# A change to a kernel

A Trainium2 kernel in raw Bass. Each change is traced through the code before it is run; then its result is given, and at the end why.

## The inputs

From the reference program:

~~~python
D_MODEL = 1024
BATCH = 1
SEQ = 1024
DEPTH = 1
DEC_BATCH = 8
DEC_SEQ = 1
PAST_LEN = 2048
PAGE_SIZE = 128
HEAD_DIM = 64
N_HEADS_SB = 8
SB_WIDTH = N_HEADS_SB * HEAD_DIM
SB_BLOCK = 128
SB_BIAS_INIT = -6.0
DIL_CONFIGS = ((128, 1), (512, 4), (2048, 16))
N_DIL_GROUPS = len(DIL_CONFIGS)
HEADS_PER_GROUP = 4
DIL_GROUP_WIDTH = HEADS_PER_GROUP * HEAD_DIM
DIL_WIDTH = N_DIL_GROUPS * DIL_GROUP_WIDTH
IN_SPLITS = (SB_WIDTH,) * 3 + (DIL_WIDTH,) * 3 + (D_MODEL,) * 2
IN_WIDTH = sum(IN_SPLITS)
ROPE_THETA = 10000.0
RMS_EPS = 1e-6
N_EXPERTS = 64
N_EXPERT_GROUPS = 8
TOPK_GROUPS = 4
TOP_K = 8
D_EXPERT = 256
D_SHARED = 256
ROUTED_SCALE = 2.5
MOE_BLOCK_PROMPT = 128
MOE_BLOCK_SAMPLE = 8
kernel_name = 'hybrid_stickbreak_dilated_moe_step'
F32 = jnp.float32
_drawn_inputs = setup_inputs
def setup_inputs(seed: int = 0) -> dict:
    key = jax.random.key(seed)
    ks = iter(jax.random.split(key, 32))
    def nrm(shape, scale=1.0):
        return jax.random.normal(next(ks), shape, jnp.float32) * scale
    def gain(shape):
        return 1.0 + nrm(shape, 0.02)
    n_pages = PAST_LEN // PAGE_SIZE
    n_used = DEC_BATCH * n_pages
    n_pool = n_used + max(1, n_used // 4)
    inp = {}
    inp['x_prompt'] = nrm((BATCH, SEQ, D_MODEL))
    inp['x_sample'] = nrm((DEC_BATCH, DEC_SEQ, D_MODEL))
    inp['cache_sb_kv'] = nrm((DEPTH, n_pool, PAGE_SIZE, 2, N_HEADS_SB, HEAD_DIM))
    inp['page_table'] = jax.random.permutation(next(ks), n_pool)[:n_used].reshape(DEC_BATCH, n_pages).astype(jnp.int32)
    for g, (win, _) in enumerate(DIL_CONFIGS):
        inp['cache_win%d_kv' % g] = nrm((DEPTH, DEC_BATCH, min(win, PAST_LEN), 2, HEADS_PER_GROUP, HEAD_DIM))
    inp['norm1_g'] = gain((DEPTH, D_MODEL))
    inp['w_in'] = nrm((DEPTH, D_MODEL, IN_WIDTH), D_MODEL ** -0.5)
    inp['qn_g'] = gain((DEPTH, HEAD_DIM))
    inp['kn_g'] = gain((DEPTH, HEAD_DIM))
    inp['sb_bias'] = SB_BIAS_INIT + nrm((DEPTH, N_HEADS_SB), 0.1)
    inp['w_br_a'] = nrm((DEPTH, SB_WIDTH, D_MODEL), SB_WIDTH ** -0.5)
    inp['w_br_b'] = nrm((DEPTH, DIL_GROUP_WIDTH, D_MODEL), DIL_GROUP_WIDTH ** -0.5)
    inp['w_out'] = nrm((DEPTH, D_MODEL, D_MODEL), D_MODEL ** -0.5)
    inp['norm2_g'] = gain((DEPTH, D_MODEL))
    inp['w_router'] = nrm((DEPTH, D_MODEL, N_EXPERTS), D_MODEL ** -0.5)
    inp['router_bias'] = nrm((DEPTH, N_EXPERTS), 0.01)
    inp['w_e_gate'] = nrm((DEPTH, N_EXPERTS, D_MODEL, D_EXPERT), D_MODEL ** -0.5)
    inp['w_e_up'] = nrm((DEPTH, N_EXPERTS, D_MODEL, D_EXPERT), D_MODEL ** -0.5)
    inp['w_e_down'] = nrm((DEPTH, N_EXPERTS, D_EXPERT, D_MODEL), D_EXPERT ** -0.5)
    inp['w_s_gate'] = nrm((DEPTH, D_MODEL, D_SHARED), D_MODEL ** -0.5)
    inp['w_s_up'] = nrm((DEPTH, D_MODEL, D_SHARED), D_MODEL ** -0.5)
    inp['w_s_down'] = nrm((DEPTH, D_SHARED, D_MODEL), D_SHARED ** -0.5)
    return inp
def setup_inputs(seed=0):
    import zlib
    import numpy as np
    out = dict(_drawn_inputs(seed))
    spreads = {}
    factors = {'qn_g': 3.554, 'kn_g': 3.178}
    for name, (base, spread) in spreads.items():
        noise = np.random.default_rng([zlib.crc32(name.encode()), seed]).standard_normal(out[name].shape)
        drawn = base * np.exp(spread * noise) if base else spread * noise
        out[name] = __import__('jax').numpy.asarray(drawn.astype(out[name].dtype))
    for name, factor in factors.items():
        out[name] = (out[name] * factor).astype(out[name].dtype)
    return out
~~~

## The kernel

This version passes the check below. Parts that the changes do not touch are left out, as marked.

~~~python
import math
from contextlib import ExitStack
import numpy as np
import concourse.bass as bass
from concourse import mybir
ALU = mybir.AluOpType
ACT = mybir.ActivationFunctionType
F32 = mybir.dt.float32
F32R = mybir.dt.float32r
I32 = mybir.dt.int32
AX_X = mybir.AxisListType.X
P = 128
D = 1024
S = 1024
NS = 8
# ... lines 16 to 19 left out
NPAGES = PAST // PAGE
HD = 64
SBH = 8
SBW = SBH * HD
# ... lines 24 to 48 left out
def gate_loads(nc, a, sc):
# ... lines 50 to 52 left out
    return dict(w_in=w_in, h_in=h_in, br_in=br_in)
# ... lines 54 to 70 left out
    at = GATE_W0 + (c + 1) * KC * P if c < OUT_EARLY else c * D
# ... lines 72 to 75 left out
def plan_projection():
    items = []
    for n in ORDER:
        width = 512 if n < 7 else 256
        for t in range(NT):
            items.append(dict(n=n, t=t, w=width, normed=3 <= n <= 5,
# ... lines 82 to 87 left out
def build(nc, a, o):
# ... lines 89 to 93 left out
    scratch = dict(
# ... lines 95 to 102 left out
        sz=dram("sz_scratch", [P, NS * NPAGES * SBH]),
# ... lines 104 to 106 left out
    with ExitStack() as ctx:
        sb = lambda name, shape, dt=F32: ctx.enter_context(nc.sbuf_tensor(name, shape, dt))
        held = []
        def semaphore(name):
            held.append(nc.alloc_semaphore(name=name))
            return held[-1]
        scratch["semaphore"] = semaphore
        scratch["gate"] = gate_loads(nc, a, scratch)
        ident = sb("ident", [P, P])
        expert_row = sb("expert_row", [1, NBLK + 1], I32)
        slot_info = sb("slot_info", [P, NBLK, 4], I32)
        with ExitStack() as attention:
            turned = attention.enter_context(nc.sbuf_tensor("turned", [P, 20, S], F32))
# ... lines 120 to 125 stand in the diff
            nc.clear_and_free_semaphores(held)
            nc.all_engine_barrier()
            phase_gate(nc, a, o, scratch, turned, oT, odT)
            branches.close()
            phase_out_route(nc, a, o, scratch, ident, turned, expert_row, slot_info)
            phase_experts(nc, a, o, scratch, ident, turned, expert_row, slot_info)
def phase_project(nc, a, o, sc, ident, turned):
    (y_prompt, y_sample, sb_prompt, sb_sample, win0_p, win0_s, win1_p, win1_s, win2_p, win2_s) = o
    win_p, win_s = (win0_p, win1_p, win2_p), (win0_s, win1_s, win2_s)
    items = plan_projection()
    NI = len(items)
    NSTAGE = 4
# ... lines 138 to 154 left out
    with ExitStack() as ctx:
        sb = lambda name, shape, dt=F32: ctx.enter_context(nc.sbuf_tensor(name, shape, dt))
        sem = sc["semaphore"]
# ... lines 158 to 165 left out
        s_z = turned[:, 15, :].rearrange("p (s a h) -> p s a h", s=NS, h=SBH)
# ... lines 167 to 186 left out
        pP = ctx.enter_context(nc.psum_tensor("pP", [P, 4, 512], F32))
        pH = ctx.enter_context(nc.psum_tensor("pH", [P, D], F32))
        pT = ctx.enter_context(nc.psum_tensor("pT", [P, 2, 512], F32))
# ... lines 190 to 268 left out
        with nc.Block() as block:
            @block.sync
            def _(sp):
# ... lines 272 to 275 left out
                def load_keys(n):
# ... lines 277 to 279 left out
                    if c == 0:
                        sp.dma_start(q[:, s % 2, :], sc["samp"][s:s + 1, 0:SBW].broadcast_to([P, SBW])).then_inc(q_in[s % 2], 16)
# ... lines 282 to 285 left out
                sp.dma_start(gain[:, :], a["norm1_g"].broadcast_to([P, D])).then_inc(gain_in, 16)
# ... lines 287 to 291 left out
                sp.dma_start(qkgain[:, 0, :], a["qn_g"].broadcast_to([P, HD])).then_inc(rope_in, 16)
                sp.dma_start(qkgain[:, 1, :], a["kn_g"].broadcast_to([P, HD])).then_inc(rope_in, 16)
# ... lines 294 to 302 left out
                for i in range(NI):
# ... lines 304 to 319 left out
                    if i == max(CHUNK_AT) + 1:
                        sp.wait_ge(s_score_ready, NCH)
                        sp.dma_start(sc["sz"], turned[:, 15, :]).then_inc(sz_out, 16)
# ... lines 323 to 348 left out
            def _(act):
# ... lines 350 to 354 left out
                def split_w(u):
# ... lines 356 to 362 left out
                    act.activation(w_hi(u), w_raw(u), ACT.Copy).then_inc(w_hi_ready, 1)
                def square(t):
# ... lines 365 to 368 left out
                    act.activation(rms[:m, t:t + 1], ss[:m, t:t + 1], ACT.Sqrt, scale=1.0 / D, bias=eps[:m, :]).then_inc(rms_ready, 1)
                def take_hT(t):
# ... lines 371 to 375 left out
                    act.activation(rawT(t), pH[:, :].rearrange("p (c t) -> p c t", t=P)[:, :, :m], ACT.Copy).then_inc(raw_ready, 1)
                    act.wait_ge(raw_ready, t + 1)
                    act.activation(hT_hi[:, :, t * P:t * P + m], rawT(t), ACT.Copy).then_inc(hi_ready, 1)
# ... lines 379 to 389 left out
                for i in range(NI + 3):
# ... lines 391 to 396 left out
                    if 0 <= j < NI and items[j]["normed"]:
                        m = rows_of(items[j]["t"])
                        act.wait_ge(sqr_used, n_normed[j + 1])
                        act.activation(hrms[:m, :], hss[:m, :], ACT.Sqrt, scale=1.0 / HD, bias=eps[:m, :]).then_inc(hrms_ready, 1)
# ... lines 401 to 407 left out
                    if i < NI:
# ... lines 409 to 418 left out
                        act.activation(stage[:m, i % NSTAGE, :w], pP[:m, i % 4, :w], ACT.Copy, scale=scale).then_inc(stage_ready, 1)
                    j = i - 3
                    if j >= 0 and items[j]["turned"]:
# ... lines 422 to 428 left out
                        if n < 2:
                            last = act.activation(turned[:, TURN_BASE[n]:TURN_BASE[n] + 4, t * P:(t + 1) * P], flipped, ACT.Copy)
                        else:
                            for pair in range(2):
# ... lines 433 to 436 left out
                                last = act.activation(dst[:, :, :, t * P // step:(t + 1) * P // step], src, ACT.Copy)
                        last.then_inc(turn_copied, 1)
            @block.vector
            def _(dve):
# ... lines 441 to 458 left out
                def norm(i):
# ... lines 460 to 465 left out
                    if n == 4:
                        by_head = lambda ap: ap.rearrange("p (a h d) -> p a h d", a=2, d=HD)
                        table = lambda g: g[:m, :, t, :].unsqueeze(2).broadcast_to([m, 2, 4, HD])
                        half = lambda ap, z: ap.rearrange("p (a h z d) -> p a h z d", a=2, z=2, d=32)[:, :, :, z, :]
                        half_table = lambda g, z: g[:m, :, t, z * 32:(z + 1) * 32].unsqueeze(2).broadcast_to([m, 2, 4, 32])
                    else:
                        b = (n - 3) // 2
                        by_head = lambda ap: ap.rearrange("p (h d) -> p h d", d=HD)
                        table = lambda g: g[:m, b, t, :].unsqueeze(1).broadcast_to([m, 8, HD])
                        half = lambda ap, z: ap.rearrange("p (h z d) -> p h z d", z=2, d=32)[:, :, z, :]
                        half_table = lambda g, z: g[:m, b, t, z * 32:(z + 1) * 32].unsqueeze(1).broadcast_to([m, 8, 32])
# ... lines 477 to 483 left out
                    dve.tensor_tensor(xh, xh, hrs[:m, :].unsqueeze(2).broadcast_to([m, 8, HD]), ALU.mult).then_inc(normed, 1)
# ... lines 485 to 487 left out
                def score_keys(n):
# ... lines 489 to 494 left out
                    dve.tensor_tensor(prod, kbuf[:, n % NKB], q[:, s % 2, :].unsqueeze(1).broadcast_to([P, GP, SBW]),
                                      ALU.mult).then_inc(s_prod_ready, 1)
                    dve.wait_ge(s_prod_ready, n + 1)
                    dve.tensor_reduce(s_z[:, s, c * GP:(c + 1) * GP, :].rearrange("p a h -> p (a h)"),
# ... lines 499 to 506 left out
                def gain_tables():
                    for b in range(2):
                        for z in range(2):
                            own, other = (qkgain[:, b:b + 1, y * 32:(y + 1) * 32].broadcast_to([P, NT, 32]) for y in (z, 1 - z))
# ... lines 511 to 586 left out
def phase_stick(nc, a, o, sc, ident, turned, oT, odT):
# ... lines 588 to 591 left out
    for hp in range(SBH // 2):
        for c in range(S // QC):
            top = (c + 1) * QC // P - 1
            for kb in range(top, -1, -1):
                off = max(0, kb * P - c * QC)
                items.append(dict(hp=hp, c=c, kb=kb, off=off, first=kb == top, last=kb == 0, diag=kb * P >= c * QC,
# ... lines 598 to 608 left out
    HH = SBH // 2
# ... lines 610 to 612 left out
    NM = NT - M0
    PW = GW + 2 * GH
    WEIGH, SHARE, PART = 8, 9, 10
    PARTS = [(t, g) for t in range(NM) for g in range(NG + 2)]
    TURN_M = [(NS - 1) * L + GATHER + 1 + t for t in range(NM)]
    assert PART + len(PARTS) <= TURN_M[0] and TURN_M[-1] < TICKS
    def at(i, step):
        s, rest = divmod(i - step, L)
        return s if rest == 0 and 0 <= s < NS else None
    pool_kv = a["cache_sb_kv"][0].rearrange("n p a h d -> n p a (h d)")
    n_pool = pool_kv.shape[0]
    with ExitStack() as ctx:
# ... lines 625 to 640 stand in the diff
        pages = sb("pages2", [1, NS * NPAGES], I32)
        s_z = sb("s_z", [P, NS, NPAGES, SBH])
        s_low = sb("s_low", [P, NPAGES, SBH])
        s_soft = sb("s_soft", [P, 2, NPAGES + 2, SBH])
        s_span = sb("s_span", [P, 2, NPAGES + NPAGES // 2, SBH])
        s_after = sb("s_after", [P, NPAGES, SBH])
        s_logit = sb("s_logit", [P, NPAGES, SBH])
        s_prob = sb("s_prob", [P, 2, NPAGES, 2, 32])
        own_head = sb("own_head", [P, HH])
        comb = sb("comb_late", [P, NM, NG, PW])
        wg = sb("wg_late", [P, NM, NG, GH])
        wd = sb("wd_late", [P, NM, NG, GH])
        top = sb("top_late", [P, NM, GH])
        den = sb("den_late", [P, NM, GH])
        in_half = sb("in_half", [P, 2])
        s_part = spare[:, :2 * HW].rearrange("p (n d) -> p n d", n=2)
        pZ = ctx.enter_context(nc.psum_tensor("pZ", [P, RZ, 2, QC], F32))
        pO = ctx.enter_context(nc.psum_tensor("pO", [P, QC], F32))
        pS = ctx.enter_context(nc.psum_tensor("pS", [P, 512], F32))
# ... lines 660 to 666 stand in the diff
        exp_ready = sem("p_exp_ready")
        ln_ready = sem("p_ln_ready")
        soft_ready = sem("p_soft_ready")
        soft_masked = sem("p_soft_masked")
# ... lines 671 to 677 stand in the diff
        pv_done = sem("p_pv_done")
        out_copied = sem("p_out_copied")
        pages_in = sem("s_pages2_in")
        z_in = sem("s_z_in")
        vs_in = [sem(f"s_v_in{i}") for i in range(NVB)]
        s_z_ready = sem("s_z_ready")
        s_low_ready = sem("s_low_ready")
        s_exp_ready = sem("s_exp_ready")
        s_ln_ready = sem("s_ln_ready")
        s_soft_ready = sem("s_soft_ready")
        s_zeros_set = sem("s_zeros_set")
        s_span_ready = sem("s_span_ready")
# ... lines 690 to 693 left out
        s_v_used = sem("s_v_used")
        s_out_copied = sem("s_out_copied")
        s_mask_ready = sem("s_mask_ready")
        s_folded = sem("s_folded")
        s_gathered = sem("s_gathered")
        comb_in = sem("m_comb_in")
        weigh_step = sem("m_weigh_step")
        wg_ready = sem("m_wg_ready")
        part_ready = sem("m_part_ready")
        mixed_psum = sem("m_mixed_psum")
        odT_ready = sem("m_odT_ready")
        with nc.Block() as block:
# ... lines 706 to 717 stand in the diff
                    sp.dma_start(comb[:m, t - M0, :, :], sc["od"][:, t * P:t * P + m, :].rearrange("g t n -> t g n")).then_inc(comb_in, 16)
                sp.wait_ge(pages_in, 16)
                for m in range(NS * NPC):
                    if m >= NVB:
                        sp.wait_ge(s_v_used, m - NVB + 1)
                    for j in range(GP):
                        pg = sp.value_load(pages[0:1, m * GP + j:m * GP + j + 1], min_val=0, max_val=n_pool - 1)
                        sp.dma_start(vbuf[:, m % NVB, j, :], pool_kv[bass.ds(pg, 1), :, 1, :].rearrange("n p d -> (n p) d")).then_inc(vs_in[m % NVB], 16)
                gate = sc["gate"]
                h_raw, w_raw, wa, wb = gate_views(turned)
                for m in range(GATE_RING):
                    sp.dma_start(w_raw[:, m], gate_weights(a, m)).then_inc(gate["w_in"][m], 16)
# ... lines 730 to 736 left out
            def _(dve):
                dve.wait_ge(consts_in, 64)
# ... lines 739 to 743 left out
                for i in range(-1, TICKS):
                    j = i - 1
                    if 0 <= j < NI:
# ... lines 747 to 751 left out
                        for par in range(2):
                            last = dve.scalar_tensor_tensor(soft[:, j % R, par, off:], pZ[:, j % RZ, par, off:], bias[:, h + par:h + par + 1],
# ... lines 754 to 769 left out
                    if j < NI:
# ... lines 771 to 774 left out
                        for par in range(2):
                            last = dve.tensor_scalar(low[:, j % R, par, off:], pZ[:, j % RZ, par, off:], bias[:, h + par:h + par + 1], 30.0,
# ... lines 777 to 802 left out
                    if s is not None:
                        z = s_z[:, s, :, :]
                        if s == 0:
                            dve.wait_ge(z_in, 16)
                        dve.tensor_tensor(z, z, bias[:, :].unsqueeze(1).broadcast_to([P, NPAGES, SBH]), ALU.add).then_inc(s_z_ready, 1)
# ... lines 808 to 812 left out
                    if s is not None:
# ... lines 814 to 817 left out
                        dve.tensor_tensor(s_soft[:, s % 2, :NPAGES, :], s_low[:, :, :], s_z[:, s, :, :], ALU.max).then_inc(s_soft_ready, 1)
                    s = at(i, LOGIT)
                    if s is not None:
# ... lines 821 to 823 left out
                        dve.tensor_tensor(s_logit[:, :, :], s_sums.rearrange("p (a h) -> p a h", h=SBH), s_z[:, s, :, :],
                                          ALU.add).then_inc(s_logit_ready, 1)
                    s = at(i, FOLD)
                    if s is not None:
# ... lines 828 to 830 left out
                        dve.tensor_tensor(s_part[:, s % 2, :].rearrange("p (h d) -> p h d", d=HD), s_out.rearrange("p (h d) -> p h d", d=HD),
                                          own_head[:, :].unsqueeze(2).broadcast_to([P, HH, HD]), ALU.mult).then_inc(s_folded, 1)
                dve.wait_ge(s_gathered, NS)
                dve.wait_ge(odT_ready, NM)
                dve.tensor_copy(oT[:, :, S:T], s_cols).then_inc(s_out_copied, 1)
            @block.gpsimd
            def _(pool):
                pool.memset(comb[:, NM - 1], 1.0).then_inc(s_zeros_set, 1)
                pool.memset(s_soft[:, :, NPAGES:, :], 0.0)
                pool.memset(s_span[:, :, NPAGES:, :], 0.0).then_inc(s_zeros_set, 1)
                pool.memset(s_prob[:, :, :, :, :], 0.0).then_inc(s_zeros_set, 1)
                pool.memset(in_half[:, :], 0.0).then_inc(s_zeros_set, 1)
# ... lines 843 to 848 stand in the diff
                        it = items[i]
                        off, prev = it["off"], it["prev"]
                        pool.wait_ge(soft_ready, i + 1)
                        if it["diag"]:
                            d = soft[:, i % R, :, off:off + P]
                            pool.tensor_tensor(d, d, before[:, :].unsqueeze(1).broadcast_to([P, 2, P]), ALU.mult).then_inc(soft_masked, 1)
                            pool.wait_ge(soft_masked, n_diag[i + 1])
                        kk = it["kb"] % 2
                        dst, old, s_ = later[:, kk], later[:, 1 - kk], soft[:, i % R]
                        if i >= 2:
                            pool.wait_ge(later_lo_ready, n_kept[i - 1])
                        last = None
# ... lines 861 to 867 left out
                    if 0 <= j < NI and items[j]["diag"]:
                        pool.wait_ge(prob_ready, j + 1)
                        d = prob[:, j % R, :, items[j]["off"]:items[j]["off"] + P]
                        pool.tensor_tensor(d, d, before[:, :].unsqueeze(1).broadcast_to([P, 2, P]), ALU.mult).then_inc(prob_masked, 1)
                    if 0 <= i - PART < len(PARTS):
# ... lines 873 to 875 left out
                        if g < NG:
                            rows = comb[:, t, g, :GW].rearrange("p (h d) -> p h d", d=HD)
                            pool.tensor_tensor(rows, rows, wg[:, t, g].unsqueeze(2).broadcast_to([P, GH, HD]), ALU.mult).then_inc(part_ready, 1)
# ... lines 879 to 882 left out
                    if s is not None:
                        pool.wait_ge(s_soft_ready, s + 1)
                        page_sp = s_soft[:, s % 2]
                        pool.tensor_tensor(s_span[:, 0, :NPAGES, :], page_sp[:, 1:NPAGES + 1, :], page_sp[:, 2:NPAGES + 2, :], ALU.add).then_inc(s_span_ready, 1)
                        pool.wait_ge(s_span_ready, 3 * s + 1)
                        pool.tensor_tensor(s_span[:, 1, :NPAGES, :], s_span[:, 0, :NPAGES, :], s_span[:, 0, 2:NPAGES + 2, :], ALU.add).then_inc(s_span_ready, 1)
                        pool.wait_ge(s_span_ready, 3 * s + 2)
                        pool.tensor_tensor(s_span[:, 0, :NPAGES, :], s_span[:, 1, :NPAGES, :], s_span[:, 1, 4:NPAGES + 4, :], ALU.add).then_inc(s_span_ready, 1)
                        pool.wait_ge(s_span_ready, 3 * s + 3)
                        if s:
                            pool.wait_ge(s_sums_ready, s)
                            pool.wait_ge(s_after_ready, s)
# ... lines 895 to 904 stand in the diff
                        off, h = items[j]["off"], 2 * items[j]["hp"]
                        act.wait_ge(sums_ready, j + 1)
                        if j >= R:
                            act.wait_ge(pv_done, j - R + 1)
                        for par in range(2):
                            last = act.activation(prob[:, j % R, par, off:], pZ[:, j % RZ, par, off:], ACT.Exp, bias=bias[:, h + par:h + par + 1])
                        last.then_inc(prob_ready, 1)
                    if 0 <= i < NI:
                        off = items[i]["off"]
                        act.wait_ge(low_ready, i + 1)
                        act.activation(low[:, i % R, :, off:], low[:, i % R, :, off:], ACT.Exp).then_inc(exp_ready, 1)
# ... lines 916 to 921 stand in the diff
                    s = at(i, LN)
                    if s is not None:
                        act.wait_ge(s_low_ready, s + 1)
                        act.activation(s_low[:, :, :], s_low[:, :, :], ACT.Exp).then_inc(s_exp_ready, 1)
                    if 0 <= i < NI:
                        off = items[i]["off"]
                        act.wait_ge(exp_ready, i + 1)
                        act.activation(low[:, i % R, :, off:], low[:, i % R, :, off:], ACT.Ln, bias=1.0).then_inc(ln_ready, 1)
                    j = i - 1
                    if 0 <= j < NI and not items[j]["last"]:
                        off, kk = items[j]["off"], items[j]["kb"] % 2
                        act.wait_ge(later_ready, j + 1)
                        if j:
                            act.wait_ge(sums_ready, j)
                        act.activation(later_hi[:, kk, :, off:], later[:, kk, :, off:], ACT.Copy).then_inc(later_hi_ready, 1)
                    if i == WEIGH:
                        act.wait_ge(weigh_step, 3)
                        act.activation(wg[:, :, :, :], wg[:, :, :, :], ACT.Exp).then_inc(wg_ready, 1)
                    if i in TURN_M:
                        t = TURN_M.index(i)
                        m, c0 = rows_of(M0 + t), (M0 + t) * P
                        act.wait_ge(mixed_psum, t + 1)
                        act.activation(odT[:, :, c0:c0 + m], pS[:, :GW].rearrange("p (c t) -> p c t", t=P)[:, :, :m], ACT.Copy).then_inc(odT_ready, 1)
                    if s is not None:
                        act.wait_ge(s_exp_ready, s + 1)
                        act.activation(s_low[:, :, :], s_low[:, :, :], ACT.Ln, bias=1.0).then_inc(s_ln_ready, 1)
# ... lines 948 to 954 stand in the diff
                    if 0 <= j < NI:
                        it = items[j]
                        off = it["off"]
                        pe.wait_ge(prob_ready, j + 1)
                        if j == 0:
                            pe.wait_ge(v_in, 16)
                        if it["diag"]:
                            pe.wait_ge(prob_masked, n_diag[j + 1])
                        n = it["hp"] * (S // QC) + it["c"]
                        if it["first"] and n:
                            pe.wait_ge(out_copied, n)
                        for par in range(2):
# ... lines 967 to 981 left out
                    if 0 <= j < NI:
# ... lines 983 to 987 left out
                        for par in range(2):
                            last = pe.matmul(pZ[:, j % RZ, par, off:], ntri[:, :], soft[:, j % R, par, off:], start=False, stop=True, skip_group_check=True)
                        if not it["first"] and prev < QC:
                            pe.wait_ge(later_lo_ready, n_kept[j])
                            for part in (later_hi, later_lo):
                                for par in range(2):
                                    last = pe.matmul(pZ[:, j % RZ, par, prev:], nones_r[:, :], part[:, 1 - it["kb"] % 2, par, prev:],
                                                     start=False, stop=True, skip_group_check=True)
                        last.then_inc(sums_ready, 1)
                    if i in TURN_M:
                        t = TURN_M.index(i)
                        m = rows_of(M0 + t)
                        pe.wait_ge(part_ready, (NG + 2) * (t + 1))
                        if t:
                            pe.wait_ge(odT_ready, t)
                        for c in range(GW // P):
                            last = pe.transpose(pS[:, c * P:c * P + m], comb[:m, t, 0, c * P:(c + 1) * P], ident[:m, :m])
                        last.then_inc(mixed_psum, 1)
# ... lines 1006 to 1011 stand in the diff
                        last.then_inc(s_gathered, 1)
                    for c in range(NPC):
                        s = at(i, VALUES[c])
                        if s is not None:
                            m = s * NPC + c
                            if c == 0:
                                pe.wait_ge(s_prob_ready, s + 1)
                            pe.wait_ge(vs_in[m % NVB], 16 * GP * (m // NVB + 1))
                            for j in range(GP):
                                for b in range(2):
                                    tile = 2 * b + j % 2
                                    last = pe.matmul(s_out[32 * tile:32 * tile + 32, :],
# ... lines 1024 to 1028 left out
                    if s is not None:
# ... lines 1030 to 1033 left out
                        pe.matmul(s_sums, ntri[:, :], s_soft[:, s % 2, :NPAGES, :].rearrange("p a h -> p (a h)"), start=True, stop=False)
                        last = pe.matmul(s_sums, nones[:, :], s_after[:, :, :].rearrange("p a h -> p (a h)"), start=False, stop=True)
                        last.then_inc(s_sums_ready, 1)
def phase_windows(nc, a, o, sc, ident, turned, odT):
    HALF = S // P // 2
    items = []
    for r in range(STEP[2]):
        items.append(dict(g=2, r=r, b=0, nk=1))
    for part in range(2):
        for r in range(STEP[1]):
            items.append(dict(g=1, r=r, b=part, nk=2 if part else 1))
        for b in range(part * HALF, (part + 1) * HALF):
            items.append(dict(g=0, r=0, b=b, nk=2 if b else 1))
    NI = len(items)
    last_item = [max(i for i, it in enumerate(items) if it["g"] == 0 and it["b"] == t) for t in range(HALF)]
    PW = GW + 2 * GH
    PR = 8
    ER = 3
    NR = NS * NG * GH
    NU = NS * NG
    caches = (a["cache_win0_kv"], a["cache_win1_kv"], a["cache_win2_kv"])
    Q0, K0, V0 = 3 * SBW, 3 * SBW + DW, 3 * SBW + 2 * DW
    NB = 3
    units_at = lambda i: [u for u in range(NU) if 1 + u // 2 == i]
    ZNEW, ZT, ZE, ZM, EM, VNEW = 2, 14, 15, 16, 17, 19
    SPV, PACK = (18, 19), (19, 20)
# ... lines 1060 to 1065 stand in the diff
        v = ap.rearrange("(l r) n -> r l n", r=STEP[it["g"]])
        return v[it["r"], block * P:(block + 1) * P, :]
    def tile_at(i, step):
        return [t for t in range(HALF) if last_item[t] + step == i]
    with ExitStack() as ctx:
        sb = lambda name, shape, dt=F32: ctx.enter_context(nc.sbuf_tensor(name, shape, dt))
        sem = sc["semaphore"]
        band = sb("band", [P, 2 * P])
        pairs = sb("pairs", [P, P])
        v = sb("v_win", [P, 3, 2, GW])
        e = sb("e_win", [P, ER, GH, 2 * P])
        nmax = sb("nmax2", [P, ER, GH])
# ... lines 1078 to 1103 left out
        pS = ctx.enter_context(nc.psum_tensor("pS_d", [P, 2, GH // 2, 2 * P], F32))
        pT = ctx.enter_context(nc.psum_tensor("pT_d", [P, GH * 2 * P], F32))
        pO = ctx.enter_context(nc.psum_tensor("pO_d", [P, 2, 512], F32))
        pM = ctx.enter_context(nc.psum_tensor("pM_d", [P, 512], F32))
        pR = ctx.enter_context(nc.psum_tensor("pR_win", [P, 512], F32))
        consts_in = sem("d_consts_in")
# ... lines 1110 to 1144 left out
        em_zero = sem("w_em_zero")
        em_ready = sem("w_em_ready")
        spv_done = sem("w_pv_done")
        s_part_ready = sem("w_part_ready")
        s_packed_ready = sem("w_packed_ready")
        s_packed_out = sem("w_packed_out")
        v_value = [16 * sum(items[j]["nk"] for j in range(i % 3, i + 1, 3)) for i in range(NI)]
        out_value = [16 * (i // PR + 1) for i in range(NI)]
        with nc.Block() as block:
            @block.sync
            def _(sp):
                sp.dma_start(pairs[:, :], a["pairs"]).then_inc(consts_in, 16)
# ... lines 1157 to 1162 stand in the diff
                        if i >= 3:
                            sp.wait_ge(pv_done, i - 2)
                        for k in range(it["nk"]):
                            rows = token_rows(sc["dv"][:, g * GW:(g + 1) * GW], it, it["b"] - it["nk"] + 1 + k)
                            sp.dma_start(v[:, i % 3, k, :], rows).then_inc(v_in[i % 3], 16)
                    if i == ZNEW:
                        sp.wait_ge(znew_ready, 1)
                        sp.dma_start(sc["znew"], znew[:, :]).then_inc(znew_out, 16)
                        sp.wait_ge(znew_out, 16)
                        sp.dma_start(zt[:, P:P + 1], sc["znew"].rearrange("s (n a) -> (s n) a", a=1)).then_inc(znew_back, 16)
                    j = i - 4
                    if j >= 0:
# ... lines 1175 to 1269 left out
            def _(act):
                for i in range(STEPS):
                    if i < NI:
# ... lines 1273 to 1276 left out
                        for h in range(GH):
                            last = act.activation(e[:, i % ER, h, :nk * P], e[:, i % ER, h, :nk * P], ACT.Exp, bias=nmax[:, i % ER, h:h + 1],
# ... lines 1279 to 1281 left out
                    if 0 <= j < NI:
# ... lines 1283 to 1286 left out
                        act.activation(eT[:, j % 2, :GH * nk * P], pT[:, :GH * nk * P], ACT.Copy).then_inc(eT_ready, 1)
                    j = i - 2
                    if 0 <= j < NI:
                        act.wait_ge(pv_done, j + 1)
                        if j >= 2:
                            act.wait_ge(o_psum, j - 1)
                        act.activation(flat_o[:, j % 2, :], pO[:, j % 2, :GW], ACT.Copy).then_inc(flat_o_ready, 1)
                    if i == ZE:
                        act.wait_ge(smax_ready, 1)
                        act.activation(zt[:, :], zt[:, :], ACT.Exp, bias=smax[:, :], accum_out=mde[:, 1:2]).then_inc(se_ready, 1)
                    for t in tile_at(i, WEIGH):
                        m = rows_of(t)
                        act.wait_ge(wg_sub, t + 1)
                        act.activation(wg[:m, t % 2, :, :], wg[:m, t % 2, :, :], ACT.Exp).then_inc(wg_ready, 1)
                    for t in tile_at(i, TURN_M):
                        m = rows_of(t)
# ... lines 1303 to 1308 stand in the diff
                def chain(ins):
                    steps[0] += 1
                    ins.then_inc(step, 1)
                    dve.wait_ge(step, steps[0])
                def score(u):
                    s, g = divmod(u, NG)
                    if g == 0:
                        dve.wait_ge(kq_in[s % NB], 64 * (s // NB + 1))
                    if u:
                        dve.wait_ge(z_ready, u)
                    for h in range(GH):
                        c, d0 = u * GH + h, g * GW + h * HD
                        last = dve.tensor_tensor_reduce(prod[:, h * HD:(h + 1) * HD], keys[:, s % NB, d0:d0 + HD], q[:, s % NB, d0:d0 + HD],
                                                        op0=ALU.mult, op1=ALU.add, scale=1.0, scalar=0.0, accum_out=z[:, c:c + 1])
                    last.then_inc(z_ready, 1)
                dve.wait_ge(consts_in, 32)
                for i in range(STEPS):
# ... lines 1326 to 1368 left out
                    if i == VNEW:
                        dve.wait_ge(mde_back, 16)
                        w3 = mden[:, :, 2:3].broadcast_to([NS, NG * GH, HD])
# ... lines 1372 to 1384 left out
                    for t in tile_at(i, MIX):
# ... lines 1386 to 1392 left out
                        dve.tensor_tensor(w, w, den[:m, :].unsqueeze(1).broadcast_to([m, NG, GH]), ALU.mult).then_inc(share_ready, 1)
                    for t in tile_at(i, WEIGH):
# ... lines 1395 to 1401 left out
                        dve.tensor_tensor(wg[:m, t % 2, :, :], cb[:, :, GW:GW + GH], top[:m, :].unsqueeze(1).broadcast_to([m, NG, GH]), ALU.subtract).then_inc(wg_sub, 1)
            @block.gpsimd
            def _(pool):
# ... lines 1405 to 1411 left out
                def mix(t):
# ... lines 1413 to 1416 left out
                    for g in range(NG):
                        pool.tensor_tensor(part[:m, g, :].rearrange("p (h d) -> p h d", d=HD), comb[:m, t % 2, g, :GW].rearrange("p (h d) -> p h d", d=HD),
                                           wg[:m, t % 2, g, :].unsqueeze(2).broadcast_to([m, GH, HD]), ALU.mult).then_inc(part_step, 1)
# ... lines 1420 to 1425 left out
                for s in range(NS):
                    if s >= NB:
                        pool.wait_ge(z_ready, NG * (s - NB + 1))
                    pool.dma_start(q[:, s % NB, :], sc["samp"][s:s + 1, Q0:Q0 + DW].broadcast_to([P, DW])).then_inc(kq_in[s % NB], 16)
# ... lines 1430 to 1443 left out
def phase_gate(nc, a, o, sc, turned, oT, odT):
# ... lines 1445 to 1452 left out
    with ExitStack() as ctx:
        sb = lambda name, shape, dt=F32: ctx.enter_context(nc.sbuf_tensor(name, shape, dt))
        sem = sc["semaphore"]
# ... lines 1456 to 1463 left out
        pG = ctx.enter_context(nc.psum_tensor("pG", [P, 2, 4, 512], F32))
# ... lines 1465 to 1476 left out
        with nc.Block() as block:
# ... lines 1478 to 1514 left out
            def _(act):
                def split(m):
# ... lines 1517 to 1519 left out
                    act.activation(w_hi[:, m % RW], w_raw[:, m % RW], ACT.Copy).then_inc(w_hi_ready, 1)
                def split_h(piece):
                    n, c0, c1 = PIECES[piece]
                    act.wait_ge(h_in[piece], 16)
                    act.activation(hT_hi[:, c0:c1, n * NC:(n + 1) * NC], h_raw[:, n, c0:c1, :], ACT.Copy).then_inc(h_hi_ready, 1)
# ... lines 1525 to 1585 left out
    at = 2 * KC * T
# ... lines 1587 to 1589 left out
    at = KC * T + 4 * D + DE // P * T
    rows.append(flat[:, at:at + D])
    at = 6 * KC * DE
    y = [flat[:, at:at + D]]
    y_tail = flat[:, at + D:at + D + D // QT]
    at = KC * T + 9 * D + P
# ... lines 1596 to 1600 left out
def phase_out_route(nc, a, o, sc, ident, turned, expert_row, slot_info):
# ... lines 1602 to 1619 left out
    at = 4 * D
# ... lines 1621 to 1630 left out
    at = D + NF * D
# ... lines 1632 to 1640 left out
    with ExitStack() as ctx:
        sb = lambda name, shape, dt=F32: ctx.enter_context(nc.sbuf_tensor(name, shape, dt))
        sem = sc["semaphore"]
# ... lines 1644 to 1662 left out
        before = sb("before_r", [P, P])
        ones = sb("ones_r", [P, P])
        earlier = sb("earlier", [P, EG, EG])
# ... lines 1666 to 1698 left out
        pY = ctx.enter_context(nc.psum_tensor("pY", [P, 2, D], F32))
        pG = pY[:, :, :].rearrange("p n (k c) -> p n k c", k=2)
        pT = ctx.enter_context(nc.psum_tensor("pT2", [P, D], F32))
        pR = ctx.enter_context(nc.psum_tensor("pR", [P, 512], F32))
        pP = ctx.enter_context(nc.psum_tensor("pP_r", [P, 512], F32))
# ... lines 1704 to 1707 left out
        consts_in = sem("r_consts_in")
# ... lines 1709 to 1757 left out
        with nc.Block() as block:
            @block.sync
            def _(sp):
                for c in range(OUT_EARLY, KC):
                    sp.dma_start(wo[c], a["w_out"][0, c * P:(c + 1) * P, :]).then_inc(w_in[c], 16)
                sp.dma_start(gain, a["norm2_g"].broadcast_to([P, D])).then_inc(gain_in, 16)
                for dst, src in ((before[:, :], a["before"]), (ones[:, :], a["ones"]), (earlier[:, :, :], a["earlier"]),
                                 (number[:, :], a["number"]), (tokid[:, :], a["tokid"]), (turn_first[:, :], a["turn_first"]),
                                 (rbias[:, :], a["router_bias"].broadcast_to([P, E]))):
                    sp.dma_start(dst, src).then_inc(consts_in, 16)
                sp.dma_start(wr[:, :, :], a["w_router"][0].rearrange("(p c) n -> p c n", c=KC)).then_inc(wr_in, 16)
                sp.wait_ge(set_up, 2)
                sp.dma_start(sc["h2"][T:, :].rearrange("(p n) d -> p n d", n=5), zero.unsqueeze(1).broadcast_to([BLK // 5, 5, D])).then_inc(zero_out, 16)
                sp.dma_start(sc["x2"][T:, :].rearrange("(p n) d -> p n d", n=5), zero.unsqueeze(1).broadcast_to([BLK // 5, 5, D])).then_inc(zero_out, 16)
                sp.wait_ge(fill_set, 1)
                sp.dma_start(by_block[:EXTRA, :].rearrange("(n b) x -> b n x", n=QT), fill.unsqueeze(1).broadcast_to([FILL, QT, 2 * BLK])).then_inc(fill_out, 16)
# ... lines 1774 to 1837 left out
            def _(pe):
# ... lines 1839 to 1883 left out
                def place(u):
                    m = rows_at(u)
                    pe.wait_ge(mask_ready, u + 1)
                    if u == 0:
                        pe.wait_ge(consts_in, 16 * NCONST)
                    else:
                        pe.wait_ge(pos_read, u)
                    pe.matmul(pP[:m, :E], before[:m, :m], mask[:m, u % 2, :], start=True, stop=False)
# ... lines 1892 to 1944 left out
            def _(act):
                def high_mix(i):
                    if i >= 2:
                        act.wait_ge(y_ready, i)
                    act.activation(mix_hi[:, i % 2, :, :], mixT[:, :, i * P:i * P + P], ACT.Copy).then_inc(mhi_ready, 1)
                def gate(i):
# ... lines 1951 to 1954 left out
                    act.activation(up[:, i % 2, :], pG[:, i % 2, 1, :NC], ACT.Copy).then_inc(silu_ready, 1)
                high_mix(0)
                for c in range(KC):
                    act.wait_ge(w_in[c], 16)
                    act.activation(wo_hi[:, c, :], wo[c], ACT.Copy).then_inc(whi_ready, 1)
                high_mix(1)
                act.wait_ge(set_up, 2)
                for b in range(NT + 2):
                    if b < NT:
# ... lines 1964 to 1973 left out
                        act.activation(rms[:m, b:b + 1], ss[:m, b:b + 1], ACT.Sqrt, scale=1.0 / D, bias=eps[:m, :]).then_inc(rms_ready, 1)
# ... lines 1975 to 1977 left out
                    if 0 <= u < NT:
                        m = rows_at(u)
                        act.wait_ge(h2T_psum, u + 1)
                        act.activation(h2T[:, :, first_row(u):first_row(u) + m], pT[:, :].rearrange("p (c t) -> p c t", t=P)[:, :, :m], ACT.Copy).then_inc(h2T_ready, 1)
# ... lines 1982 to 2000 left out
            def _(dve):
# ... lines 2002 to 2006 left out
                bc = lambda ap, shape: ap.broadcast_to(shape)
# ... lines 2008 to 2115 left out
                dve.wait_ge(consts_in, 16 * NCONST)
# ... lines 2117 to 2179 left out
def phase_experts(nc, a, o, sc, ident, turned, expert_row, slot_info):
# ... lines 2181 to 2192 left out
    with ExitStack() as ctx:
        sb = lambda name, shape, dt=F32: ctx.enter_context(nc.sbuf_tensor(name, shape, dt))
        sem = sc["semaphore"]
# ... lines 2196 to 2212 left out
        pX = ctx.enter_context(nc.psum_tensor("pX", [P, 2, 512], F32))
        pG = ctx.enter_context(nc.psum_tensor("pG_e", [P, 2, DE], F32))
        pW = ctx.enter_context(nc.psum_tensor("pW_e", [P, 512], F32))
        pH = ctx.enter_context(nc.psum_tensor("pH_e", [P, 512], F32))
        pY = ctx.enter_context(nc.psum_tensor("pY_e", [P, D], F32))
        pQ = ctx.enter_context(nc.psum_tensor("pQ_e", [P, 512], F32))
# ... lines 2219 to 2251 left out
        with nc.Block() as block:
# ... lines 2253 to 2446 left out
            def _(act):
                def gu_high(it, j, k):
# ... lines 2449 to 2452 left out
                    act.activation(ghi[:, r, k, :, :].rearrange("p c f -> p (c f)"), w[:, r, k, :], ACT.Copy).then_inc(ghi_ready, 1)
                def rows_high(it, j, q):
# ... lines 2455 to 2458 left out
                    act.activation(xhi[:, r, 4 * q:4 * q + 4, :], pX[:, q, :].rearrange("p (c t) -> p c t", t=P), ACT.Copy).then_inc(xhi_ready, 1)
                def w_high(it, j):
# ... lines 2461 to 2464 left out
                    act.activation(whi[:, r, :], w[:, r, 2, :], ACT.Copy).then_inc(whi_ready, 1)
# ... lines 2466 to 2475 left out
                def hid_high(it, j):
# ... lines 2477 to 2480 left out
                    act.activation(hhi[:, r, :, :], hT, ACT.Copy).then_inc(hhi_ready, 1)
                def put(it, j):
# ... lines 2483 to 2486 left out
                    act.activation(y[j], pY[:, :], ACT.Copy, scale=scale[:, j, 2:3]).then_inc(y_copied, 1)
                    if j == LONG:
                        act.activation(y_tail, pQ[:, :QW], ACT.Copy, scale=scale[:, j, 3:4]).then_inc(y_copied, 1)
# ... lines 2490 to 2599 left out
_INS = ['x_prompt', 'x_sample', 'cache_sb_kv', 'page_table', 'cache_win0_kv', 'cache_win1_kv', 'cache_win2_kv',
        'norm1_g', 'w_in', 'qn_g', 'kn_g', 'sb_bias', 'w_br_a', 'w_br_b', 'w_out', 'norm2_g', 'w_router', 'router_bias',
        'w_e_gate', 'w_e_up', 'w_e_down', 'w_s_gate', 'w_s_up', 'w_s_down']
_OUTS = ([(1, S, D), (NS, 1, D), (1, 1, S, 2, SBH, HD), (1, NS, 1, 2, SBH, HD)]
         + [s for w in WIN for s in ((1, 1, min(w, S), 2, GH, HD), (1, NS, w, 2, GH, HD))])
def shape_constants():
# ... lines 2606 to 2608 left out
    c["ntri"] = -(i >= j).astype(np.float32)
    c["nones"] = -np.ones((P, P), np.float32)
    c["ones"] = np.ones((P, P), np.float32)
    g = np.arange(EG)
    c["earlier"] = np.broadcast_to((g[None, :] < g[:, None]).astype(np.float32), (P, EG, EG)).copy()
# ... lines 2614 to 2616 left out
    c["turn_first"] = np.broadcast_to(np.arange(0, NBLK, TURN, dtype=np.float32), (P, NBLK // TURN)).copy()
    c["number"] = i.astype(np.float32)
    c["before"] = (i < j).astype(np.float32)
# ... lines 2620 to 2646 left out
~~~

## The check

Each version is built for the chip and then run in the instruction-level simulator with its race detector on. The run must end, and the outputs must be finite and agree with the reference within bounds. A version can fail by a data race, a semaphore race, a deadlock, NaN or inf, wrong values, a read of memory that it has not written, or a refusal by the build. The simulator fills memory that was never written with NaN and refuses most reads of bytes that still belong to an earlier tile.

## Change 1, to the kernel above

~~~diff
--- before.py
+++ after.py
@@ -120,6 +120,11 @@
             phase_project(nc, a, o, scratch, ident, turned)
             branches = ctx.enter_context(ExitStack())
             odT = branches.enter_context(nc.sbuf_tensor("odT", [P, GW // P, T], F32))
+            tri = branches.enter_context(nc.sbuf_tensor("tri", [P, 3, P], F32))
+            nones_r = branches.enter_context(nc.sbuf_tensor("nones_r", [P, P], F32R))
+            bias = branches.enter_context(nc.sbuf_tensor("bias", [P, SBH], F32))
+            scratch["stick"] = dict(ntri=tri[:, 0], nones=tri[:, 1], before=tri[:, 2], nones_r=nones_r, bias=bias,
+                                    consts_in=semaphore("p_consts_in"), nones_ready=semaphore("p_nones_ready"))
             phase_windows(nc, a, o, scratch, ident, turned, odT)
             oT = branches.enter_context(nc.sbuf_tensor("oT", [P, SBH // 2, T], F32))
             phase_stick(nc, a, o, scratch, ident, turned, oT, odT)
@@ -625,16 +630,13 @@
         sb = lambda name, shape, dt=F32: ctx.enter_context(nc.sbuf_tensor(name, shape, dt))
         sem = sc["semaphore"]
         v = sb("v_rows", [P, S // P, SBW])
-        bias = sb("bias", [P, SBH])
-        ntri = sb("ntri", [P, P])
-        nones = sb("nones", [P, P])
-        before = sb("before", [P, P])
+        stick = sc["stick"]
+        bias, ntri, nones, before, nones_r = (stick[k] for k in ("bias", "ntri", "nones", "before", "nones_r"))
         low = sb("low", [P, R, 2, QC])
         soft = sb("soft", [P, R, 2, QC])
         later = sb("later", [P, 2, 2, QC])
         later_hi = sb("later_hi", [P, 2, 2, QC], F32R)
         later_lo = sb("later_lo", [P, 2, 2, QC], F32R)
-        nones_r = sb("nones_r", [P, P], F32R)
         prob = sb("prob", [P, R, 2, QC])
         spare = turned[:, 8:, :].rearrange("p a b -> p (a b)")
         vbuf = spare[:, 2 * HW:2 * HW + NVB * GP * SBW].rearrange("p (n j d) -> p n j d", n=NVB, d=SBW)
@@ -660,7 +662,7 @@
         s_sums = pS[:, :NPAGES * SBH]
         s_out = pS[:, NPAGES * SBH:NPAGES * SBH + HW]
         s_cols = pS[:, NPAGES * SBH + HW:NPAGES * SBH + HW + NS * SBH // 2].rearrange("p (n s) -> p n s", s=NS)
-        consts_in = sem("p_consts_in")
+        consts_in = stick["consts_in"]
         v_in = sem("p_v_in")
         z_ready = sem("p_z_ready")
         low_ready = sem("p_low_ready")
@@ -671,7 +673,7 @@
         later_ready = sem("p_later_ready")
         later_hi_ready = sem("p_later_hi_ready")
         later_lo_ready = sem("p_later_lo_ready")
-        nones_ready = sem("p_nones_ready")
+        nones_ready = stick["nones_ready"]
         sums_ready = sem("p_sums_ready")
         prob_ready = sem("p_prob_ready")
         prob_masked = sem("p_prob_masked")
@@ -706,12 +708,8 @@
             @block.sync
             def _(sp):
                 sp.dma_start(pages[:, :], a["page_table"].rearrange("s (n a) -> a (s n)", a=1)).then_inc(pages_in, 16)
-                sp.dma_start(bias[:, :], a["sb_bias"].broadcast_to([P, SBH])).then_inc(consts_in, 16)
-                sp.dma_start(ntri[:, :], a["ntri"]).then_inc(consts_in, 16)
-                sp.dma_start(nones[:, :], a["nones"]).then_inc(consts_in, 16)
-                sp.dma_start(before[:, :], a["before"]).then_inc(consts_in, 16)
+                sp.dma_start(s_z[:, :, :, :].rearrange("p s a h -> p (s a h)"), sc["sz"]).then_inc(z_in, 16)
                 sp.dma_start(v[:, :, :], o[2][0, 0, :, 1].rearrange("(t p) h d -> p t (h d)", p=P)).then_inc(v_in, 16)
-                sp.dma_start(s_z[:, :, :, :].rearrange("p s a h -> p (s a h)"), sc["sz"]).then_inc(z_in, 16)
                 sp.wait_ge(s_zeros_set, 1)
                 for t in range(M0, NT):
                     m = rows_of(t)
@@ -843,6 +841,7 @@
                 pool.wait_ge(s_zeros_set, 4)
                 for b in range(2):
                     pool.memset(in_half[64 * b:64 * b + 64, b:b + 1], 1.0).then_inc(s_zeros_set, 1)
+                pool.wait_ge(s_zeros_set, 6)
                 pool.wait_ge(consts_in, 64)
                 for i in range(TICKS):
                     if i < NI:
@@ -895,10 +894,6 @@
                         pool.tensor_tensor(s_after[:, :, :], s_span[:, 0, :NPAGES, :], s_span[:, 0, 8:NPAGES + 8, :], ALU.add).then_inc(s_after_ready, 1)
             @block.scalar
             def _(act):
-                act.wait_ge(consts_in, 64)
-                act.preload_act_table_set("natural_log_exp_and_others")
-                act.wait_ge(s_zeros_set, 4)
-                act.activation(nones_r[:, :], nones[:, :], ACT.Copy).then_inc(nones_ready, 1)
                 for i in range(-1, TICKS):
                     j = i - 2
                     if 0 <= j < NI:
@@ -916,6 +911,8 @@
                     s = at(i, PROB)
                     if s is not None:
                         act.wait_ge(s_logit_ready, s + 1)
+                        if s == 0:
+                            act.wait_ge(s_zeros_set, 4)
                         if s >= 2:
                             act.wait_ge(s_v_used, NPC * (s - 1))
                         act.activation(s_prob[:, s % 2, :, :, :HH], s_logit[:, :, :].rearrange("p a (b h) -> p a b h", h=HH), ACT.Exp).then_inc(s_prob_ready, 1)
@@ -948,7 +945,6 @@
             @block.tensor
             def _(pe):
                 pe.wait_ge(consts_in, 64)
-                pe.wait_ge(s_zeros_set, 6)
                 pe.wait_ge(nones_ready, 1)
                 for i in range(-1, TICKS):
                     j = i - 3
@@ -1006,6 +1002,8 @@
                     s = at(i, GATHER)
                     if s is not None:
                         pe.wait_ge(s_folded, s + 1)
+                        if s == 0:
+                            pe.wait_ge(s_zeros_set, 6)
                         for hp in range(SBH // 2):
                             last = pe.matmul(s_cols[:, hp, s:s + 1], s_part[:, s % 2, (hp % 2) * P:(hp % 2 + 1) * P], in_half[:, hp // 2:hp // 2 + 1],
                                              start=True, stop=True, skip_group_check=True)
@@ -1060,6 +1058,8 @@
     PARTS = ((0, 1), (2,))
     WEIGH, MIX, TURN_M = 7, 8, 10
     STEPS = NI + 4
+    STICK = 5
+    stick = sc["stick"]
     def tokens(ap, it, first_block, blocks):
         return by_residue(ap, it["g"])[:, it["r"], first_block * P:(first_block + blocks) * P]
     def token_rows(ap, it, block):
@@ -1157,6 +1157,10 @@
                 sp.dma_start(band[:, :], a["band"]).then_inc(consts_in, 16)
                 sp.dma_start(new[:, :], sc["samp"][:, Q0:]).then_inc(new_in, 16)
                 for i in range(NI + 4):
+                    if i == STICK:
+                        sp.dma_start(stick["bias"][:, :], a["sb_bias"].broadcast_to([P, SBH])).then_inc(stick["consts_in"], 16)
+                        for name in ("ntri", "nones", "before"):
+                            sp.dma_start(stick[name], a[name]).then_inc(stick["consts_in"], 16)
                     if i < NI:
                         it = items[i]
                         g = it["g"]
@@ -1303,6 +1307,9 @@
                         act.wait_ge(mixed_psum, t + 1)
                         act.activation(odT[:, :, t * P:t * P + m], pM[:, :2 * P].rearrange("p (c t) -> p c t", c=2)[:, :, :m],
                                        ACT.Copy).then_inc(odT_ready, 1)
+                act.wait_ge(stick["consts_in"], 64)
+                act.activation(stick["nones_r"][:, :], stick["nones"], ACT.Copy).then_inc(stick["nones_ready"], 1)
+                act.preload_act_table_set("natural_log_exp_and_others")
             @block.vector
             def _(dve):
                 steps = [0]
~~~

### Trace

1. Hunks in order.
- `build`: `tri` [P,3,P], `nones_r` [P,P] F32R and `bias` [P,8] are allocated under `branches`. Semaphores `p_consts_in` and `p_nones_ready` are created there too, all handed on in `scratch["stick"]`.
- `phase_stick` allocations: `bias`, `ntri`, `nones`, `before` and `nones_r` now come from that dict.
- `consts_in` and `nones_ready` are taken from the dict.
- SP in stick: the four constant loads go; the `s_z` load moves ahead of the `v` load.
- Pool: a new `pool.wait_ge(s_zeros_set, 6)`.
- ACT in stick: the `consts_in` wait, table preload, `s_zeros_set` wait and the `nones_r` copy go.
- ACT at PROB: wait of 4 on `s_zeros_set` when `s == 0`.
- PE: the early wait of 6 goes; it reappears at GATHER when `s == 0`.
- `phase_windows`: `STICK = 5`, four SP loads at `i == STICK`, and an ACT tail with wait, copy and preload.

2. Lifetime of the new tensors. They enter `branches` after `odT` and before `phase_windows`; `oT` enters after that phase. `branches.close()` comes after `phase_gate`, so the bytes written in windows stay owned through stick. The windows phase's own `ExitStack` opens above them and closes before `oT` is allocated, so the stack order holds. No windows or stick tensor can be placed over `tri`.

3. Space. `tri` is 3*128*4 = 1536 bytes per partition, `nones_r` 512, `bias` 32: 2080 in all. In stick this replaces 32 + 3*512 + 512 = 2080 bytes, a net of zero. In windows and in gate it is new. The allocations of windows (lines 1078 to 1103) and of gate (1456 to 1463) are left out, so neither total can be formed. Growth is about 2 KiB of roughly 208 KiB.

4. Shapes and legality. `tri[:, 0]` is a [P,P] pattern, and later `ntri[:, :]`, `nones[:, :]` and `before[:, :].unsqueeze(1)` slice it as a 2-D operand. Its row is 128 contiguous words at partition step one tensor row, as the SBUF page requires. `a["sb_bias"].broadcast_to([P, SBH])` keeps its former form. The copy into `nones_r` is still an ACT copy of fp32 to F32R in SBUF, and PE still reads it beside the rounded `later_hi` and `later_lo`. Closed.

5. Do the constants arrive? On SP in windows, NI is 16 + 2*8 + 8 = 32 items if STEP is (1, 4, 16). The loop runs over `range(NI + 4)` and meets 5 once. One `bias` load and three others add 16 each: 64. The ACT tail waits for `stick["consts_in"]` at 64, the full sum, so although four DMAs share the semaphore no partial fill can satisfy it. The Trainium skill's DMA page warns against intermediate counts; none is waited on.

6. Could the ACT tail deadlock? It stands after the whole `for i in range(STEPS)` loop. SP at i=5 needs only what SP needed at i=4, and the loads themselves have no wait before them. SP at later steps needs ACT's loop results, none of which sits behind the tail. Closed.

7. Is the memory under `tri` free when the loads write it? Before windows it belonged to project tensors, and formerly to windows tensors such as `band`, which SP wrote at the very start of the block. The new loads come later than that. Project's last drains lie in left-out lines (323 to 348), but whatever covered the earlier `band` load at the block's start also stands ahead of step 5 on the same SP stream. What shifts by 2080 bytes is still written only after the project block.

8. Readers in stick. PE: `pe.wait_ge(consts_in, 64)` and `pe.wait_ge(nones_ready, 1)` stay. DVE: `dve.wait_ge(consts_in, 64)` stays and precedes `bias` reads. Pool: wait of 64 stays before `before` is read. ACT reads `bias` in `ACT.Exp, bias=bias[:, h + par:h + par + 1]` with no wait on `consts_in` in the stick block. ACT itself waited for 64 in the windows tail, earlier on its own stream, and nothing writes `bias` after. Closed. Are the semaphores cleared in between? `nc.clear_and_free_semaphores(held)` comes only after `phase_stick`, and both are made through `semaphore(...)`, so they are in `held` and keep 64 and 1.

9. Table set. The copy runs before `preload_act_table_set("natural_log_exp_and_others")`. Copy is in every set by the ScalarE page, and Exp and Ln are both in that set. The page also says a pass puts loads before activations that need one. The preload sitting a block earlier costs at most time.

10. The split of `s_zeros_set`. Pool adds: comb 1, (s_soft none), s_span 2, s_prob 3, in_half 4; after `wait_ge(4)`, two half memsets give 5 and 6. SP waits 1, ACT 4, Pool 4 and 6, PE 6. Increments 5 and 6 are held behind Pool's own wait of 4, so value 4 can be met only by the first four. Value 6 is the sum of all.

11. What did the removed ACT wait cover? `s_prob` zeros against ACT's write `s_prob[:, s % 2, :, :, :HH]`. The first such write is at PROB with s=0, and the new wait stands above it. s=1 writes the other parity, zeroed by the same memset and later on the same ACT stream. Does any other early ACT access touch memset memory? `low`, `prob`, `later_hi`, `s_low` and `wg` are not memset; `wg` goes through `weigh_step`. Closed.

12. What did PE's early wait of 6 cover? `in_half` at GATHER, whose s=0 wait now stands before the matmul. `s_prob` is read after `s_prob_ready`, which ACT signals after its own wait of 4. `comb` is read after `part_ready` from Pool, itself past 4. `s_soft[:, s % 2, :NPAGES, :]` does not include the zeroed tail. `s_after` comes from Pool after its adds. Closed.

13. Indirect reliance in DVE. Does DVE touch memset bytes it formerly reached only after PE or ACT? Its `s_soft` write stops at `:NPAGES`, outside the memset. Its comb reading (left-out lines) would hang on `comb_in`, whose DMAs SP issues after `s_zeros_set` 1, covering the memset of `comb[:, NM - 1]`. `own_head` is not among Pool's memsets. Nothing opens.

14. Pool's wait of 6 comes after both memsets, on its own increments, so it always ends. Pool's tail reading `s_span` and `s_soft` was already behind 4; cores that run ahead are covered.

15. SP order swap. `s_z` is loaded from `sc["sz"]`, written in project by `sp.dma_start(sc["sz"], turned[:, 15, :])`, two phases earlier; the wait on `sz_out` is not among the printed lines, but the swap passes only the `v` load, which supplies no wait. `z_in` is 16 before DVE reads; `v_in` 16 before PE reads. Different buffers, different semaphores.

16. Weighing. No printed line leaves a moved read without a writer and wait. The riskiest access is ACT's `bias` read in stick, closed by `act.wait_ge(stick["consts_in"], 64)` in the windows tail. Next comes the first `s_prob` write, closed by the new wait of 4. The remaining doubt is 2080 bytes more in windows and gate, whose sums cannot be formed, and name clashes in unseen lines. The forecast is a pass.

Verdict before the run: it passes the check (chance of passing: 86 in 100).

### Result

The version passed the check. It also gave the right result on a Trainium2 chip.

## Why change 1 passed

A near version failed with a data race:

~~~text
RaceCondition: Serialization hazard (Pool instruction with Q7 core 0 writing SBUF partitions 64-79 then Pool instruction with Q7 core 4 writing SBUF partitions 64-79): the earlier instruction is Pool instruction #164 and engine Pool is only synchronized with Pool instructions through #162 when the current instruction issues; two Q7 cores both reading, or both writing, the same 16 SBUF partitions at the same time can corrupt data and hang the Pool engine (seen on trn2 hardware). Make the Pool engine wait for the earlier instruction's completion before it issues the current one.
Earlier instruction:
[cut]
~~~

From that version to this one:

~~~diff
--- before.py
+++ after.py
@@ -842,4 +842,5 @@
                 for b in range(2):
                     pool.memset(in_half[64 * b:64 * b + 64, b:b + 1], 1.0).then_inc(s_zeros_set, 1)
+                pool.wait_ge(s_zeros_set, 6)
                 pool.wait_ge(consts_in, 64)
                 for i in range(TICKS):
~~~

The easiest break is between Pool's setup memsets and its main loop. `pool.memset(in_half[64 * b:64 * b + 64, b:b + 1], 1.0)` with b = 1 starts at partition 64, so Q7 core 0 writes partitions 64-79. A main-loop operation on all 128 partitions, such as the mask of `soft`, starts at partition 0, so core 4 writes 64-79. The GPSIMD page says each core starts the next instruction when its own share is done, so issue order does not keep the two apart.

The added `pool.wait_ge(s_zeros_set, 6)` counts both half memsets before the loop. Without it, `pool.wait_ge(s_zeros_set, 4)` covers only what precedes them. The message fits: Pool is synchronized through #162, and #164 is likely the b = 1 memset. The later instruction is cut; it is likely the first masking `pool.tensor_tensor`. The deciding rule, two cores on the same 16 partitions, comes from the message.

Before the change, `pe.wait_ge(s_zeros_set, 6)` stood ahead of all PE work. Pool's first `soft_ready` depends on PE's scores through DVE, likely in lines left out, so it ordered the memsets indirectly. The change moves that wait to GATHER, and Pool's own wait replaces it.

The trace in hindsight. The forecast was right, but no step closed the deciding risk. Step 14 saw that the wait of 6 follows both memsets and said only "cores that run ahead are covered", without the start-64 against start-0 core overlap. Step 12 listed what PE's early wait covered and missed Pool's order after its own memsets. Step 5 is false in "16 + 2*8 + 8 = 32": that sum is 40; STEP is (1, 4, 8), and the items are 8 + 8 + 8 = 24. Step 7 guessed at project's last drains, and steps 13 and 15 rested on left-out lines. The pass settles the doubts over space in windows and gate and over name clashes.

To carry over. When a wait on setup memsets is moved later on another engine, check whether it also ordered Pool behind its own memsets, above all where one starts at a nonzero partition and the next Pool operation starts at 0, so different Q7 cores meet on the same 16 partitions.
